# A change to a kernel

A Trainium2 kernel in Tile. Each change is traced through the code before it is run; then its result is given, and at the end why.

## The inputs

From the reference program:

~~~python
D_MODEL = 1024
BATCH = 1
SEQ = 1024
DEPTH = 1
CHUNK = 64
N_META = 16
D_MIX = D_MODEL
D_ATTN = D_MIX // 2
HEAD_DIM = 64
N_HEADS = D_ATTN // HEAD_DIM
D_POOL = D_MIX - D_ATTN
POOL_WINDOWS = (2, 4, 8, 16)
N_POOL_GROUPS = len(POOL_WINDOWS)
POOL_GROUP_DIM = D_POOL // N_POOL_GROUPS
D_IN = 3 * D_ATTN + N_HEADS + D_POOL
D_FF = ((8 * D_MODEL + 3 * 256 - 1) // (3 * 256)) * 256
Q_BLOCK = 128
EPS = 1e-6
kernel_name = "hymba_fox_poolformer_block"
_drawn_inputs = setup_inputs
def setup_inputs(seed: int = 0) -> dict:
    key = jax.random.key(seed)
    ks = jax.random.split(key, 16)
    x = jax.random.normal(ks[0], (BATCH, SEQ, D_MODEL), jnp.float32)
    meta_tokens = jax.random.normal(ks[1], (N_META, D_MODEL), jnp.float32)
    norm1_w = 1.0 + 0.05 * jax.random.normal(ks[2], (DEPTH, D_MODEL), jnp.float32)
    w_in = jax.random.normal(ks[3], (DEPTH, D_MODEL, D_IN), jnp.float32) * D_MODEL ** -0.5
    w_in = w_in.at[:, :, 3 * D_ATTN:3 * D_ATTN + N_HEADS].multiply(0.1)
    b_fgate = 2.0 + 2.0 * jax.random.uniform(ks[4], (DEPTH, N_HEADS), jnp.float32)
    q_norm_w = 1.0 + 0.05 * jax.random.normal(ks[5], (DEPTH, HEAD_DIM), jnp.float32)
    k_norm_w = 1.0 + 0.05 * jax.random.normal(ks[6], (DEPTH, HEAD_DIM), jnp.float32)
    w_pool = jax.random.normal(ks[7], (DEPTH, N_POOL_GROUPS, POOL_GROUP_DIM, POOL_GROUP_DIM),
                               jnp.float32) * POOL_GROUP_DIM ** -0.5
    pool_scale = 1.0 + 0.1 * jax.random.normal(ks[8], (DEPTH, D_POOL), jnp.float32)
    w_out = jax.random.normal(ks[9], (DEPTH, D_MIX, D_MODEL), jnp.float32) * D_MIX ** -0.5
    norm2_w = 1.0 + 0.05 * jax.random.normal(ks[10], (DEPTH, D_MODEL), jnp.float32)
    w_gate = jax.random.normal(ks[11], (DEPTH, D_MODEL, D_FF), jnp.float32) * D_MODEL ** -0.5
    w_up = jax.random.normal(ks[12], (DEPTH, D_MODEL, D_FF), jnp.float32) * D_MODEL ** -0.5
    w_down = jax.random.normal(ks[13], (DEPTH, D_FF, D_MODEL), jnp.float32) * D_FF ** -0.5
    return {"x": x, "meta_tokens": meta_tokens, "norm1_w": norm1_w, "w_in": w_in,
            "b_fgate": b_fgate, "q_norm_w": q_norm_w, "k_norm_w": k_norm_w,
            "w_pool": w_pool, "pool_scale": pool_scale, "w_out": w_out,
            "norm2_w": norm2_w, "w_gate": w_gate, "w_up": w_up, "w_down": w_down}
def setup_inputs(seed=0):
    import zlib
    import numpy as np
    out = dict(_drawn_inputs(seed))
    spreads = {}
    factors = {'q_norm_w': 6.835, 'k_norm_w': 6.639}
    for name, (base, spread) in spreads.items():
        noise = np.random.default_rng([zlib.crc32(name.encode()), seed]).standard_normal(out[name].shape)
        drawn = base * np.exp(spread * noise) if base else spread * noise
        out[name] = __import__('jax').numpy.asarray(drawn.astype(out[name].dtype))
    for name, factor in factors.items():
        out[name] = (out[name] * factor).astype(out[name].dtype)
    return out
~~~

## The kernel

This version passes the check below. Parts that the changes do not touch are left out, as marked.

~~~python
from contextlib import ExitStack
import concourse.bass as bass
import concourse.tile as tile
from concourse import mybir
from concourse._compat import with_exitstack
FT = mybir.dt.float32
FR = mybir.dt.float32r
AF = mybir.ActivationFunctionType
OP = mybir.AluOpType
AX = mybir.AxisListType
D = 1024
KT = D // 128
META = 16
SEQ = 1024
L = META + SEQ
NH = 8
HD = 64
NP = NH // 2
FF = 2816
NF = FF // 128
ST = 9
EPS = 1e-6
BIG = 1e30
CH3 = ((0, 348), (348, 346), (694, 346))
CHQ = ((16, 512), (528, 512))
PRE = 0
VC, VK = 768, 6
RA, LW = 10, 4
NB = (3, 6)
CW, KW, SW, W1 = 2, 2, 3, 3
TL = (2, 3)
NKEEP = 16
LL, LS = 4, 2
LA = 3
MAXN = {0: (2, 0, 0), 1: (0, 2, 2, 2, 2, 2, 2)}
SUBV = 2
MID = 1
AGE = 2
FILL = [0] * 8 + [14 / 40] * 8
@with_exitstack
def block_kernel(ctx, tc, hT, n1w, w_f, w_v, w_u, w_qk, b_f, qnw, knw, w_pool, pscale, w_out, n2w, w_g, w_up, w_d, outT):
    nc = tc.nc
    U = ctx.enter_context(tc.tile_pool(name="U", bufs=1))
    DR = ctx.enter_context(tc.tile_pool(name="DR", bufs=1, space=bass.MemoryType.DRAM))
    PSP = ctx.enter_context(tc.tile_pool(name="PSP", bufs=8, space=bass.MemoryType.PSUM))
    ctx.enter_context(tc.manual_schedule())
    NU, NHS, NAUX = 40, 12, 3
    cnt = [0]
    def nm(s):
        cnt[0] += 1
        return f"{s}_{cnt[0]}"
    def ut(cols, dt=FT, s="u"):
        return U.tile([128, cols], dt, tag="u", bufs=NU, padded_shape=None, name=nm(s))
    def hs(cols, dt=FT, s="h"):
        return U.tile([128, cols], dt, tag="hs", bufs=NHS, name=nm(s))
    def ps(s="ps"):
        return PSP.tile([128, 512], FT, tag="ps", name=nm(s))
    def const(shape, dt, s):
        return U.tile(shape, dt, name=s, bufs=1)
    def f(ap):
        return ap.bitcast(FT)
    mm = nc.tensor.matmul
    V, A, G = nc.vector, nc.scalar, nc.gpsimd
    def table(i):
        A.add_instruction(mybir.InstLoadActFuncSet(name=nc.get_next_instruction_name(), engine=mybir.EngineType.Activation,
                                                   act_func_set_id=i, ins=[], outs=[]))
    onesf = const([128, 128], FT, "onesf")
    G.memset(onesf, 1.0)
    identf = hs(128, FT, "identf")
    G.affine_select(identf, onesf, pattern=[[1, 128]], compare_op=OP.is_equal, fill=0.0, base=0, channel_multiplier=-1)
    ident = const([128, 128], FR, "ident")
    V.tensor_copy(ident, identf)
    ones = const([128, 128], FR, "ones")
    V.tensor_copy(ones, onesf)
    tri = const([128, 128], FT, "tri")
    G.affine_select(tri, onesf, pattern=[[1, 128]], compare_op=OP.is_ge, fill=0.0, base=0, channel_multiplier=-1)
    bones = const([128, 128], FR, "bones")
    G.memset(f(bones), 0.0)
    for i in range(2):
        V.tensor_copy(bones[64 * i:64 * i + 64, 64 * i:64 * i + 64], onesf[64 * i:64 * i + 64, 0:64])
    maskA = const([128, 128], FR, "maskA")
    maskf = hs(128, FT, "maskf")
    G.memset(maskf, 0.0)
    G.affine_select(maskf, maskf, pattern=[[1, 128]], compare_op=OP.is_ge, fill=-BIG, base=0, channel_multiplier=-1)
    V.tensor_copy(maskA, maskf)
    maskB = const([128, 512], FT, "maskB")
    G.memset(maskB, 0.0)
    G.affine_select(maskB[:, 384:], maskB[:, 384:], pattern=[[-1, 128]], compare_op=OP.is_ge, fill=-BIG, base=0, channel_multiplier=1)
    sel = const([16, 8], FT, "sel")
    V.tensor_copy(sel, onesf[:16, :8])
    G.affine_select(sel, sel, pattern=[[1, 8]], compare_op=OP.is_equal, fill=0.0, base=0, channel_multiplier=-1)
    sel2 = hs(8, FT, "sel2")
    G.affine_select(sel2[:16], onesf[:16, :8], pattern=[[1, 8]], compare_op=OP.is_equal, fill=0.0, base=8, channel_multiplier=-1)
    V.tensor_add(sel, sel, sel2[:16])
    n1 = const([128, KT], FT, "n1")
    n2 = const([128, KT], FT, "n2")
    qw = const([128, 1], FT, "qw")
    kw = const([128, 1], FT, "kw")
    psc = const([128, 4], FT, "psc")
    bfg = const([128, NH], FT, "bfg")
    nc.sync.dma_start(n1, n1w)
    def split_w(stage, cols, mk, he, le):
        h, l = mk(cols, FR, "wh"), mk(cols, FR, "wl")
        if he is A:
            A.activation(h, stage, AF.Copy)
        else:
            he.tensor_copy(h, stage)
        le.tensor_tensor(l, stage, f(h), op=OP.subtract)
        return h, l
    def load(src, cols, mk, eng=None):
        t = mk(cols, FT, "wst")
        (eng or nc.sync).dma_start(t, src)
        return t
    def aux(cols, dt=FT, s="ax"):
        return U.tile([128, cols], dt, tag="aux", bufs=NAUX, name=nm(s))
    def rsqrt_newton(g, t, tmp, e1=None):
        (e1 or V).tensor_tensor(tmp, t, g, op=OP.mult)
        V.scalar_tensor_tensor(tmp, tmp, -0.5, g, op0=OP.mult, op1=OP.mult)
        V.scalar_tensor_tensor(g, tmp, 1.5, g, op0=OP.add, op1=OP.mult)
    table(6)
    xh, xl = [], []
    sqacc = None
    wfs = const([128, KT, 16], FR, "wfs")
    fg_ps = [ps("fg") for _ in CH3]
    k0_ps = [ps("k0") for _ in CH3]
    wv = []
    def prep_v(i):
        s = load(w_v[:, 2 * i:2 * i + 2, :].rearrange("p k f -> p (k f)"), 1024, aux)
        h, l = ut(1024, FR, "wh"), ut(1024, FR, "wl")
        A.activation(h[:, :VC], s[:, :VC], AF.Copy)
        if VC < 1024:
            V.tensor_copy(h[:, VC:], s[:, VC:])
        V.tensor_tensor(l, s, f(h), op=OP.subtract)
        wv.append((h, l))
    wk0s = aux(1024, FT, "wk0s")
    wk0 = w_qk[1].rearrange("p k f -> p (k f)")
    wk0h, wk0l = ut(1024, FR, "wh"), ut(1024, FR, "wl")
    def wk0_split(W):
        A.activation(wk0h[:, W], wk0s[:, W], AF.Copy)
        V.tensor_tensor(wk0l[:, W], wk0s[:, W], f(wk0h)[:, W], op=OP.subtract)
    A.dma_start(wk0s[:, :128], wk0[:, :128])
    A.dma_start(wk0s[:, 128:], wk0[:, 128:])
    wf = hs(KT * 8, FT, "wf")
    A.dma_start(wf, w_f.rearrange("p k f -> p (k f)"))
    for k in range(KT):
        xs = ut(L, FT, "xs")
        if k == 0:
            for o, n in CH3:
                nc.sync.dma_start(xs[:, o:o + n], hT[:, 0, o:o + n])
        else:
            nc.sync.dma_start(xs, hT[:, k, :])
        if k == 0:
            wk0_split(slice(0, 128))
            wf3 = wf.rearrange("p (k f) -> p k f", k=KT)
        h, l = ut(L, FR, "xh"), ut(L, FR, "xl")
        for o, n in CH3 if k == 0 else [(0, L)]:
            A.activation(h[:, o:o + n], xs[:, o:o + n], AF.Copy, scale=n1[:, k:k + 1])
            V.scalar_tensor_tensor(l[:, o:o + n], xs[:, o:o + n], n1[:, k:k + 1], f(h)[:, o:o + n], op0=OP.mult, op1=OP.subtract)
            if k == 0 and o == 0:
                V.tensor_copy(wfs[:, :, 0:8], wf3)
                V.tensor_tensor(wfs[:, :, 8:16], wf3, f(wfs)[:, :, 0:8], op=OP.subtract)
        xh.append(h)
        xl.append(l)
        if k == 0:
            wk0_split(slice(128, 1024))
            sqacc = ut(L, FT, "sqacc")
            A.activation(sqacc, xs, AF.Square)
        else:
            sq = ut(L, FT, "sq")
            A.activation(sq, xs, AF.Square)
            G.tensor_tensor(sqacc, sqacc, sq, op=OP.add)
        s0, s1 = k == 0, k == KT - 1
        W = slice(128 * k, 128 * k + 128)
# ... lines 174 to 180 left out
        if k == 3:
            for t, src in ((n2, n2w), (psc, pscale), (bfg, bass.AP(tensor=b_f.tensor, offset=b_f.offset, ap=[[0, 128], [1, NH]]))):
                A.dma_start(t, src)
            for t, src in ((qw, qnw), (kw, knw)):
                for i in range(2):
                    A.dma_start(t[64 * i:64 * i + 64], src)
        if k >= VK:
            prep_v(k - VK)
    V.tensor_scalar(kw, kw, 8.0, None, op0=OP.mult)
# ... lines 190 to 192 left out
    for c, (o, n) in enumerate(CH3):
        A.activation(fgT[:16, o:o + n], fg_ps[c][:16, :n], AF.Copy)
    v32 = [ut(1024, FT, "v32") for _ in range(5)]
    rcol = const([128, ST], FT, "rcol")
    def v_mm(j):
        sz = min(128, L - 128 * j)
        T = slice(128 * j, 128 * j + sz)
        p = ps("v")
        for k in range(KT):
            vh, vl = wv[k // 2]
            W = slice(512 * (k % 2), 512 * (k % 2) + 512)
            mm(p[:sz], xh[k][:, T], vh[:, W], start=k == 0, stop=False)
            mm(p[:sz], xh[k][:, T], vl[:, W], start=False, stop=False)
            mm(p[:sz], xl[k][:, T], vh[:, W], start=False, stop=k == KT - 1)
        return p
    def v_evac(j, p):
        sz = min(128, L - 128 * j)
        A.activation(v32[j // 2][:sz, 512 * (j % 2):512 * (j % 2) + 512], p[:sz], AF.Copy, scale=rcol[:sz, j:j + 1])
    vp = v_mm(0)
    acch, accl = split_w(sqacc, L, ut, A, V)
# ... lines 213 to 216 left out
        sz = min(128, L - 128 * j)
# ... lines 218 to 225 left out
    A.activation(rcol, qcol, AF.Ln)
    A.activation(rcol, rcol, AF.Exp, scale=-0.5)
    rsqrt_newton(rcol, qcol, rtmp)
    for c, (o, n) in enumerate(CH3):
# ... lines 230 to 235 left out
    def qk_evac(p, n, cols, w, out):
        h, l, s = hs(n, FR, "sqh"), hs(n, FR, "sql"), hs(n, FT, "sq")
        A.activation(h, p[:, :n], AF.Square)
        A.activation(s, p[:, :n], AF.Square)
        V.tensor_tensor(l, s, f(h), op=OP.subtract)
        def rest():
# ... lines 242 to 246 left out
            A.activation(g, t, AF.Ln)
            A.activation(g, g, AF.Exp, scale=-0.5)
            G.tensor_tensor(s2, t, g, op=OP.mult)
            def last():
                V.scalar_tensor_tensor(s2, s2, -0.5, g, op0=OP.mult, op1=OP.mult)
                V.scalar_tensor_tensor(g, s2, 1.5, g, op0=OP.add, op1=OP.mult)
                V.scalar_tensor_tensor(out, p[:, :n], w, g, op0=OP.mult, op1=OP.mult)
            later.append(last)
        later.append(rest)
    def run_later(now):
        for g in now:
            g()
# ... lines 259 to 266 left out
    KAT = []
    def gates():
# ... lines 269 to 275 left out
        pz3 = pz[:, :72].rearrange("p (j h) -> p j h", h=8)
        V.tensor_tensor(z3[:, 0:8], pz3[:, 0:8], rcol[:, 0:8, None].to_broadcast([128, 8, 8]), op=OP.mult)
        V.tensor_tensor(z3[:16, 8:9], pz3[:16, 8:9], rcol[:16, 8:9, None].to_broadcast([16, 1, 8]), op=OP.mult)
        V.tensor_tensor(z3, z3, bfg[:, None, :].to_broadcast([128, ST, 8]), op=OP.add)
        mn, d = hs(72, FT, "mn"), hs(72, FT, "d")
        V.tensor_scalar(mn, z, 0.0, None, op0=OP.min)
        V.scalar_tensor_tensor(d, mn, 2.0, z, op0=OP.mult, op1=OP.subtract)
        A.activation(d, d, AF.Exp)
        table(5)
        A.activation(d, d, AF.Ln, bias=1.0)
        table(6)
        lf = hs(72, FT, "lf")
        V.tensor_tensor(lf, mn, d, op=OP.subtract)
        yield
        pl, pt = ps("cl"), ps("ct")
        mm(pl[:, :72], tri, lf, start=True, stop=True)
        mm(pt[:, :72], onesf, lf, start=True, stop=True)
        tot, pre = hs(72, FT, "tot"), hs(72, FT, "pre")
        A.activation(tot, pt[:, :72], AF.Copy)
        V.memset(pre[:, 0:8], 0.0)
        for j in range(1, ST):
# ... lines 297 to 299 left out
        c3 = cum.rearrange("p (j h) -> p j h", h=8)
        KAT.append(ut(L, FR, "kat"))
        kaf = hs(32 * ST, FR, "ka")
        ka4 = kaf.rearrange("p (j h e) -> p j h e", h=8, e=4)
        V.tensor_copy(ka4[:, :, :, 2:4], onesf[:, None, 0:16].to_broadcast([128, ST, 16]).rearrange("p j (h e) -> p j h e", e=2))
        V.tensor_scalar(ka4[:, :, :, 0:1], c3[:, :, :, None], -1.0, None, op0=OP.mult)
        V.scalar_tensor_tensor(ka4[:, :, :, 1:2], c3[:, :, :, None], -1.0, f(ka4)[:, :, :, 0:1], op0=OP.mult, op1=OP.subtract)
        yield
        pk = None
        for j in range(ST):
# ... lines 310 to 312 left out
            o = 128 * (j % 4)
            nc.tensor.transpose(pk.bitcast(FR)[:32, o:o + sz], kaf[:sz, 32 * j:32 * j + 32], ident[:sz, :sz])
            if j % 4 == 3 or j == ST - 1:
                A.activation(KAT[0][:32, 512 * (j // 4):512 * (j // 4) + o + sz], pk[:32, :o + sz], AF.Copy)
        yield
    order = [("q", 0)] + [(c, i) for i in range(1, NP - 1) for c in "kq"]
    order += [("u", g) for g in (3, 2, 1, 0)] + [("k", NP - 1), ("q", NP - 1)]
    staged = []
    def load_w(x):
        c, i = order[x]
        return load((w_u[i] if c == "u" else w_qk[2 * i + (c == "k")]).rearrange("p k f -> p (k f)"), 1024, aux)
    gt = gates()
    for j in range(2, ST):
# ... lines 326 to 330 left out
        if j == 2:
            A.activation(rb, qrow, AF.Ln)
            A.activation(rb, rb, AF.Exp, scale=-0.5)
            rtm = ut(L, FT, "rtm")
            rsqrt_newton(rb, qrow, rtm)
# ... lines 336 to 340 left out
    def proj_mm(w, o, n):
        wh, wl = w
        p = ps("pj")
        for k in range(KT):
            W = slice(128 * k, 128 * k + 128)
            mm(p[:, :n], wh[:, W], xh[k][:, o:o + n], start=k == 0, stop=False)
            mm(p[:, :n], wl[:, W], xh[k][:, o:o + n], start=False, stop=False)
            mm(p[:, :n], wh[:, W], xl[k][:, o:o + n], start=False, stop=k == KT - 1)
        return p
    pooled, late_u, psplit = [None] * 4, [], {}
    def pool(g, u):
        src = u
        for i in range(g + 1):
            w = 1 << i
            lo = 2 * w - 1
            dst = ut(L, FT, "uw")
            G.tensor_tensor(dst[:, lo:], src[:, lo:], src[:, lo - w:L - w], op=OP.add)
            src = dst
        pooled[g] = u[:, META:]
        def last():
            V.scalar_tensor_tensor(pooled[g], src[:, META:], 1.0 / (2 << g), pooled[g], op0=OP.mult, op1=OP.subtract)
        late_u.append(last)
    v_evac(ST - 1, vp)
    for x, (c, i) in enumerate(order):
        if x + 2 < len(order):
            staged.append(load_w(x + 2))
        if c == "u":
            t = ut(L, FT, "u")
        else:
            t = ut(L if c == "k" else SEQ, FT, c + "32")
            (k32 if c == "k" else q32)[i] = t
        if x + 1 == len(order):
            now, later[:] = later[:], []
# ... lines 374 to 377 left out
            for k in range(KT):
                W = slice(128 * k, 128 * k + 128)
# ... lines 380 to 393 left out
            break
        for o, n in CHQ if c == "q" else CH3:
            p = proj_mm(wcur, o, n)
            if o < 512 and n + o < 600 and x + 1 < len(order):
                wnext = split_w(staged.pop(0), 1024, ut, A, V)
            now, later[:] = later[:], []
            if o > 512 and late_u:
                late_u.pop(0)()
            if c == "u":
                V.tensor_tensor(t[:, o:o + n], p[:, :n], rb[:, o:o + n], op=OP.mult)
            else:
                a = o - META if c == "q" else o
                qk_evac(p, n, slice(o, o + n), kw if c == "k" else qw, t[:, a:a + n])
            run_later(now)
        if c == "u":
            pool(i, t)
        wcur = wnext
    mixp = [None] * 4
    def pool_map(g):
        ph, pl = psplit[g]
        h, l = ut(SEQ, FR, "mph"), ut(SEQ, FR, "mpl")
        W = slice(128 * g, 128 * g + 128)
        for b in range(2):
            S = slice(512 * b, 512 * b + 512)
            p = ps("pm")
            mm(p, wph[:, W], ph[:, S], start=True, stop=False)
            mm(p, wpl[:, W], ph[:, S], start=False, stop=False)
            mm(p, wph[:, W], pl[:, S], start=False, stop=True)
            A.activation(h[:, S], p, AF.Copy, scale=psc[:, g:g + 1])
            V.scalar_tensor_tensor(l[:, S], p, psc[:, g:g + 1], f(h)[:, S], op0=OP.mult, op1=OP.subtract)
        mixp[g] = (h, l)
    h2 = [None] * KT
    mixa = []
    def out_mm(mix, w, half):
        p = ps("o")
        S = slice(512 * half, 512 * half + 512)
        n = len(mix)
        for k in reversed(range(n)):
            h, l = mix[k]
            W = slice(128 * k, 128 * k + 128)
            mm(p, w[0][:, W], h[:, S], start=k == n - 1, stop=False)
            mm(p, w[1][:, W], h[:, S], start=False, stop=False)
            mm(p, w[0][:, W], l[:, S], start=False, stop=k == 0)
        return p
    fill_q = []
    split_done = []
    jobs = []
    def out_load(x):
        mix_of, ks, m, first = jobs[x]
        n = 128 * sum(k1 - k0 for k0, k1 in ks)
        s, o = (hs if n <= 512 else aux)(n, FT, "wos"), 0
        for k0, k1 in ks:
            nc.sync.dma_start(s[:, o:o + 128 * (k1 - k0)], w_out[m, :, k0:k1, :].rearrange("p k f -> p (k f)"))
            o += 128 * (k1 - k0)
        return s
    def h_load(x):
        if x < len(jobs) and jobs[x][3] and h2[jobs[x][2]] is None:
            h2[jobs[x][2]] = ut(SEQ, FT, "h2")
            nc.sync.dma_start(h2[jobs[x][2]], hT[:, jobs[x][2], META:])
    def out_split(s):
        n = s.shape[1]
        if n > 512:
            return split_w(s, n, aux, A, G)
        t = aux(2 * n, FR, "wo")
        h, l = t[:, :n], t[:, n:]
        A.activation(h, s, AF.Copy)
        G.tensor_tensor(l, s, f(h), op=OP.subtract)
        return h, l
    wo = {}
    def fill(n):
        while n and fill_q and fill_q[0][0] <= len(split_done):
            fill_q.pop(0)[1]()
            n -= 1
    def out_job(x, b, p=None):
        mix_of, ks, m, first = jobs[x]
        if b == 0:
            if x not in wo:
                wo[x] = out_split(out_load(x))
            for y in (x + 1, x + 2):
                if y < len(jobs) and y not in wo:
                    wo[y] = out_load(y)
            h_load(x)
            h_load(x + 1)
        p = out_mm(mix_of(), wo[x], b) if p is None else p
        S = slice(512 * b, 512 * b + 512)
        V.tensor_tensor(h2[m][:, S], p, h2[m][:, S], op=OP.add)
        if b == 1:
            wo.pop(x)
        elif x + 1 < len(jobs):
            wo[x + 1] = out_split(wo[x + 1])
    def out_fill(need, mix_of, ks, ms, first):
        for m in ms:
            x = len(jobs)
            jobs.append((mix_of, ks, m, first))
            fill_q.extend([(need, lambda x=x: out_job(x, 0)), (need, lambda x=x: out_job(x, 1))])
    vhb = []
    for i in range(2):
        vhb.append([ut(192 * nj, FR, "vh").rearrange("p (j c) -> p j c", c=192) for nj in (5, 4)])
        for t, nj in zip(vhb[i], (5, 4)):
            V.tensor_copy(t[:, :, 64:128], onesf[:, None, 0:64].to_broadcast([128, nj, 64]))
    Mc = [const([128, 4, 68], FR, f"Mc{i}") for i in range(2)]
    for t in Mc:
        G.memset(f(t), 0.0)
        V.tensor_copy(t[:, :, 64:66], onesf[:, 0:8].rearrange("p (a e) -> p a e", e=2))
    heads = {}
    SE = V
    def stack(h):
        q, k = q32[h // 2], k32[h // 2]
        dma = nc.sync.dma_start
        T, B = slice(0, 64), slice(64, 128)
        R, O = (T, B) if h % 2 == 0 else (B, T)
        t = []
        def start():
            t.extend([ut(SEQ, FR, "Q1"), ut(SEQ, FR, "Q2"), ut(L, FR, "K1"), ut(L, FR, "K2")])
            dma(f(t[1])[64:66], f(KAT[0])[4 * h + 2:4 * h + 4, :SEQ])
            dma(f(t[3])[64:68], f(KAT[0])[4 * h:4 * h + 4])
        def kc(o, n):
            C = slice(o, o + n)
            A.activation(t[2][R, C], k[R, C], AF.Copy)
            dma(f(t[3])[T, C], f(t[2])[R, C])
            if h % 2:
                dma(f(t[2])[T, C], f(t[2])[B, C])
        def qc(o, n):
            C = slice(o, o + n)
            A.activation(t[0][R, C], q[R, C], AF.Copy)
            dma(f(t[0])[O, C], f(t[0])[R, C])
        def ql(o, n):
            C = slice(o, o + n)
            SE.tensor_tensor(t[1][T, C], q[R, C], f(t[0])[R, C], op=OP.subtract)
        def kl(o, n):
            C = slice(o, o + n)
            SE.tensor_tensor(t[2][B, C], k[R, C], f(t[2])[R, C], op=OP.subtract)
            if o:
                heads[h] = tuple(t)
        bg.extend([start, lambda: kc(0, 520), lambda: kc(520, 520), lambda: qc(0, 512), lambda: qc(512, 512),
                   lambda: ql(0, 512), lambda: kl(0, 520), lambda: ql(512, 512), lambda: kl(520, 520)])
    def vsplit(h):
        for j, a, e in ((0, 0, 2), (2, 0, 2), (4, 0, 1), (5, 1, 2), (6, 0, 2), (8, 0, 1)):
            def piece(j=j, a=a, e=e):
                sz = min(128, L - 128 * j)
                src = v32[j // 2].rearrange("p (a c) -> p a c", c=512)[:sz, a:e, 64 * h:64 * h + 64]
                t, J = vhb[h % 2][j // 5], slice(j % 5, j % 5 + e - a)
                A.activation(t[:sz, J, 0:64], src, AF.Copy)
                G.tensor_tensor(t[:sz, J, 128:192], src, f(t)[:sz, J, 0:64], op=OP.subtract)
            bg.append(piece)
    bg = []
    def background(n):
        while n and bg:
            bg.pop(0)()
            n -= 1
    mparts = {}
    def mx_steps(h, b):
        Q1, Q2, K1, K2 = heads[h]
        mp = U.tile([128, 4, 3], FT, tag="mp", bufs=3, name=nm("mp"))
        mparts[h, b] = mp
        V.memset(mp, -3e38)
        steps = []
        for a in range(4):
            i = 4 * b + a
            T = slice(128 * i, 128 * i + 128)
            Ls = META + 128 * (i + 1)
            nch = -(-Ls // 512)
            sizes = {1: [Ls], 2: [Ls // 2] * 2, 3: [348, 346, 346]}[nch]
            o = 0
            for c, n in enumerate(sizes):
                def step(T=T, o=o, n=n, a=a, c=c, last=c == nch - 1):
                    p = ps("s")
                    mm(p[:, :n], Q1[:, T], K1[:, o:o + n], start=True, stop=False)
                    mm(p[:, :n], Q2[0:66, T], K2[0:66, o:o + n], start=False, stop=True)
                    if last:
                        V.tensor_tensor_reduce(p[:, :n], p[:, :n], maskB[:, 512 - n:], 1.0, -3e38, OP.add, OP.max,
                                               accum_out=mp[:, a, c:c + 1])
                    else:
                        V.tensor_reduce(mp[:, a, c:c + 1], p[:, :n], op=OP.max, axis=AX.X)
                steps.append(step)
                o += n
        return steps
    mcount = [0]
    def mt(h, b):
        Q2 = heads[h][1]
        mc = Mc[mcount[0] % 2]
        mcount[0] += 1
        mx = U.tile([128, 4], FT, tag="mx", bufs=3, name=nm("mx"))
        V.tensor_reduce(mx, mparts[h, b], op=OP.max, axis=AX.X)
        V.tensor_scalar(mc[:, :, 66:67], mx[:, :, None], -1.0, None, op0=OP.mult)
        V.scalar_tensor_tensor(mc[:, :, 67:68], mx[:, :, None], -1.0, f(mc)[:, :, 66:67], op0=OP.mult, op1=OP.subtract)
        def fin():
            p = ps("mt")
            for a in range(4):
                nc.tensor.transpose(p.bitcast(FR)[:68, 128 * a:128 * a + 128], mc[:, a, :], ident)
            A.activation(Q2[64:68, 512 * b:512 * b + 512], p[64:68], AF.Copy)
        return fin
    a32 = {}
    def sp_steps(h, b):
        Q1, Q2, K1, K2 = heads[h]
        vb = vhb[h % 2]
        last_j = 4 if b == 0 else ST - 1
        state = {}
        def cols_of(j):
            lo = 128 * j - META - 512 * b
            return lo, max(lo, 0)
        def front(js, g):
            p = ps("st")
            p32, ph = ut(512, FT, "p32"), hs(512, FR, "ph")
            g["p32"], g["ph"], g["parts"] = p32, ph, []
            o = 0
            for j in js:
                sz = min(128, L - 128 * j)
                lo, c0 = cols_of(j)
                n = 512 - c0
                T, F = slice(128 * j, 128 * j + sz), slice(512 * b + c0, 512 * b + 512)
                x0 = c0 - lo
                nx = min(n, 128 - x0)
                mm(p[:sz, o:o + n], K1[:, T], Q1[:, F], start=True, stop=False)
                if nx > 0:
                    mm(p[:sz, o:o + nx], ident[:sz, :sz], maskA[:sz, x0:x0 + nx], start=False, stop=False)
                mm(p[:sz, o:o + n], K2[:68, T], Q2[:68, F], start=False, stop=True)
                if g["parts"] and g["parts"][-1][0] == sz:
                    g["parts"][-1][2] = o + n
                else:
                    g["parts"].append([sz, o, o + n])
                o += n
            for sz, o0, o1 in g["parts"]:
                A.activation(ph[:sz, o0:o1], p[:sz, o0:o1], AF.Exp)
                A.activation(p32[:sz, o0:o1], p[:sz, o0:o1], AF.Exp)
        def mid(g, sub):
            ph, pl, p32 = g["ph"], hs(512, FR, "pl"), g["p32"]
            g["P"] = ph, pl
            for sz, o0, o1 in g["parts"]:
                sub.tensor_tensor(pl[:sz, o0:o1], p32[:sz, o0:o1], f(ph)[:sz, o0:o1], op=OP.subtract)
        def back(js, g):
            if js[0] == 0:
                state["pv"] = ps("pv")
            pv = state["pv"]
            ph, pl = g["P"]
            o = 0
            for j in js:
                sz = min(128, L - 128 * j)
                lo, c0 = cols_of(j)
                n = 512 - c0
                v = vb[j // 5][:sz, j % 5]
                mm(pv[:, c0:], v[:, 0:128], ph[:sz, o:o + n], start=j == 0, stop=False)
                mm(pv[:64, c0:], v[:, 128:192], ph[:sz, o:o + n], start=False, stop=False)
                mm(pv[:, c0:], v[:, 0:128], pl[:sz, o:o + n], start=False, stop=j == last_j)
                o += n
        N, Dn = slice(0, 64), slice(64, 128)
        def end_a():
            pv = state["pv"]
            r = state["r"] = ut(512, FT, "r")
            A.activation(r[Dn], pv[Dn], AF.Ln)
            A.activation(r[Dn], r[Dn], AF.Exp, scale=-1.0)
        def end_b():
            pv, r = state["pv"], state["r"]
            if h % 2 == 0 and b == 0:
                a32[h // 2] = ut(SEQ, FT, "a32")
            V.tensor_tensor(pv[Dn], pv[Dn], r[Dn], op=OP.mult)
            V.scalar_tensor_tensor(r[N], pv[Dn], 2.0, r[Dn], op0=OP.subtract, op1=OP.mult)
            E = slice(64 * (h % 2), 64 * (h % 2) + 64)
            V.scalar_tensor_tensor(a32[h // 2][E, 512 * b:512 * b + 512], pv[N], -1.0, r[N], op0=OP.mult, op1=OP.mult)
            if h % 2:
                if b == 0:
                    mixa.append((ut(SEQ, FR, "mh"), ut(SEQ, FR, "ml")))
                mh, ml = mixa[h // 2]
                S = slice(512 * b, 512 * b + 512)
                def piece():
                    A.activation(mh[:, S], a32[h // 2][:, S], AF.Copy)
                    (V if h == NH - 1 else G).tensor_tensor(ml[:, S], a32[h // 2][:, S], f(mh)[:, S], op=OP.subtract)
                bg.extend([piece] + [lambda: None] * 6 + [lambda: split_done.append(h)])
        groups = ((0,), (1,), (2, 3, 4)) if b == 0 else ((0,), (1,), (2,), (3,), (4,), (5,), (6, 7, 8))
        out = []
        for x, js in enumerate(groups):
            g = {}
            out.append((lambda js=js, g=g: front(js, g), lambda sub, g=g: mid(g, sub), lambda js=js, g=g: back(js, g),
                        (end_a, end_b) if x == len(groups) - 1 else None))
        return out
    units = [(h, b) for h in range(NH) for b in range(2)]
    out_fill(0, lambda: mixp, ((4, 8),), range(0, 8), True)
    wo0 = out_load(0)
    out_fill(4, lambda: mixa[0:2], ((0, 2),), range(0, 8), False)
    wo[0] = out_split(wo0)
    h_load(0)
    wo[1] = out_load(1)
    for g in (3, 2, 1, 0):
        pool_map(g)
    stack(0)
    for x in range(2):
        fill(1)
        background(3)
        now, later[:] = later[:], []
        run_later(now)
    background(4)
    vsplit(0)
    for _ in range(7):
        fill(1)
        background(2)
    stack(1)
    for s in mx_steps(*units[0]):
        s()
        background(2)
    fin = mt(*units[0])
    fill(2)
    fin()
    acc = [None, None]
    wc = []
    def wc_prep(i):
        s = hs(512, FT, "wos")
        nc.sync.dma_start(s.rearrange("p (m c) -> p m c", m=2), w_out[2 * i:2 * i + 2, :, 2:4, :].rearrange("m p k f -> p m (k f)"))
        t = ut(1024, FR, "wc")
        A.activation(t[:, :512], s, AF.Copy)
        G.tensor_tensor(t[:, 512:], s, f(t)[:, :512], op=OP.subtract)
        for m in range(2):
            wc.append((t[:, 256 * m:256 * m + 256], t[:, 512 + 256 * m:768 + 256 * m]))
    def c_job(m, b):
        p = out_mm(mixa[2:4], wc[m], b)
        S = slice(512 * b, 512 * b + 512)
        V.tensor_tensor(h2[m][:, S], p, h2[m][:, S], op=OP.add)
        sq = hs(512, FT, "sq2")
        A.activation(sq, h2[m][:, S], AF.Square)
        if m == 0:
            acc[b] = sq
        else:
            G.tensor_tensor(acc[b], acc[b], sq, op=OP.add)
    def spill(ms, b):
        for m in ms:
            nc.sync.dma_start(h2d[m][:, 512 * b:512 * b + 512], h2[m][:, 512 * b:512 * b + 512])
    h2d = [DR.tile([128, SEQ], FT, name=f"h2d{m}") for m in range(KT)]
    r2 = [None, None]
    comb = {}
    def norm2(b):
        st = {}
        def n_a():
            st["a"] = split_w(acc[b], 512, hs, A, V)
        def n_b():
            ah, al = st["a"]
            p, st["t"] = ps("n2"), hs(512, FT, "t2")
            mm(p, ones, ah, start=True, stop=False)
            mm(p, ones, al, start=False, stop=True)
            V.tensor_scalar(st["t"], p, 1.0 / D, EPS, op0=OP.mult, op1=OP.add)
        def n_c():
            r2[b] = hs(512, FT, "r2")
            A.activation(r2[b], st["t"], AF.Ln)
            A.activation(r2[b], r2[b], AF.Exp, scale=-0.5)
        def n_d():
            rsqrt_newton(r2[b], st["t"], hs(512, FT, "tm2"))
        return [n_a, n_b, n_c, n_d]
    def x_half(k, b):
        S = slice(512 * b, 512 * b + 512)
        V.scalar_tensor_tensor(h2[k][:, S], h2[k][:, S], n2[:, k:k + 1], r2[b], op0=OP.mult, op1=OP.mult)
    def x_split(name, k, src, e):
        c = ut(1024, FR, "cb")
        comb.setdefault(name, [None] * 4)[k] = c
        A.activation(c[:, :512], src, AF.Copy)
        dl.append((name, lambda: e.tensor_tensor(c[:, 512:], src, f(c)[:, :512], op=OP.subtract)))
    def x_pieces(b):
        def one(k):
            if k < KT:
                x_half(k, b)
            if k:
                x_split(f"B{k // 5 + 1}{b + 1}", (k - 1) % 4, h2[k - 1][:, 512 * b:512 * b + 512], SE2[k - 1])
        return [(("X", b, k - 1), lambda k=k: one(k)) for k in range(KT + 1)]
    pq, dl = [], []
    def work(n):
        while n and (pq or dl):
            now, dl[:] = dl[:], []
            if pq:
                pq.pop(0)[1]()
            for _, g in now:
                g()
            n -= 1
    def need(tag, name):
        while tag and any(t == tag for t, _ in pq):
            work(1)
        for x in [x for x in dl if x[0] == name]:
            x[1]()
            dl.remove(x)
    def norm_pieces(b, n):
        g = norm2(b)
        pq.append((None, g[0]))
        pq.extend([(None, lambda: None)] * n + [(None, x) for x in g[1:]])
    for m in range(KT):
        fill_q.extend([(7, lambda m=m: c_job(m, 0)), (7, lambda: work(1))])
    def first_half():
        spill(range(KT), 0)
        norm_pieces(0, NB[0])
        pq.extend(x_pieces(0))
# ... lines 779 to 782 left out
    def max_next(k):
        while k:
            if not mq:
                if not ahead or ahead[0][0] not in heads:
                    return
                u = ahead.pop(0)
                mq.extend((u, x) for x in mx_steps(*u))
            u, x = mq.pop(0)
            x()
            if not mq:
                fins.append((u, mt(*u), step))
            k -= 1
# ... lines 795 to 798 left out
    def finish(age):
        while fins and fins[0][2] <= step - age:
            u, g, _ = fins.pop(0)
            g()
            ready.add(u)
    behind, mids, ends = [], [], []
    def drain(to):
        while len(behind) > to:
            g, e = behind.pop(0)
            for m in mids:
                m(V)
            mids.clear()
            g()
            if e:
                e[0]()
                ends.append(e[1])
    hidd = [DR.tile([128, SEQ], FT, name=f"hidd{i}") for i in range(NF)]
    NPR = NF // 2
    SEQ7 = (1, 2, 6, 7, 5, 3, 4)
    BOF = {1: "B11", 2: "B21", 3: "B22", 4: "T4", 5: "T1", 6: "T2", 7: "T3"}
# ... lines 819 to 826 left out
    DROP = range(NKEEP, NF - TL[0])
# ... lines 828 to 830 left out
    def d_ahead(x):
        while dnext[0] < len(dseq) and dnext[0] <= x + LL:
            r, ft = dseq[dnext[0]]
            wraw[r, ft] = load(w_d[ft, :, 512 * r:512 * r + 512], 512, hs)
            if r == 0 or ft in DROP:
                hraw[r, ft] = load(hidd[ft], SEQ, aux)
            dnext[0] += 1
        while dnext[1] < len(dseq) and dnext[1] <= x + LS:
            r, ft = dseq[dnext[1]]
            if (r, ft) in hraw:
                hid[ft] = split_w(hraw.pop((r, ft)), SEQ, ut, A, V)
            s, t = wraw.pop((r, ft)), ut(1024, FR, "wd")
            A.activation(t[:, :512], s, AF.Copy)
            G.tensor_tensor(t[:, 512:], s, f(t)[:, :512], op=OP.subtract)
            wd[r, ft] = t
            dnext[1] += 1
    ws, gate, waiting = {}, {}, []
    WE, UE, XE, SE2 = (V, V, G), G, (V, G, V, G), (V,) * 8
    W0E = {11: V, 12: V, 21: V, 22: G}
    def w_raw(i, u):
        src = (w_up if u else w_g)[i].rearrange("p a k f -> p (a k f)")
        d = ws[i, u] = {"raw": [load(src[:, 1024 * a:1024 * a + 1024], 1024, ut) for a in range(2)], "s": {}}
        r = d["raw"]
        d["A"] = {11: r[0][:, :512], 12: r[0][:, 512:], 21: r[1][:, :512], 22: r[1][:, 512:]}
    w0 = {}
    def w0_load():
        for u in range(2):
            w_raw(0, u)
    def w0_prep(u, n):
        t = w0[u, n] = ut(1024, FR, "w0")
        src = ws[0, u]["A"][n]
        A.activation(t[:, :512], src, AF.Copy)
        dl.append((("w0", n), lambda: W0E[n].tensor_tensor(t[:, 512:], src, f(t)[:, :512], op=OP.subtract)))
    def w_prep(x):
        i, u, j = stream[x]
        d = ws[i, u]
        B = d["A"]
        E = WE[x % len(WE)]
# ... lines 869 to 873 left out
        if j == 3:
            G.tensor_tensor(B[12], B[12], B[11], op=OP.subtract)
        src = B[{1: 11, 2: 12, 6: 11, 7: 21, 5: "s1", 3: 12, 4: 22}[j]]
        t = ut(1024, FR, "ws")
        A.activation(t[:, :512], src, AF.Copy)
        E.tensor_tensor(t[:, 512:], src, f(t)[:, :512], op=OP.subtract)
        d["s"][j] = t
    def product(x):
        i, u, j = stream[x]
        w, p = ws[i, u]["s"].pop(j), ps("gu")
        for k in range(4):
            W, Wl = slice(128 * k, 128 * k + 128), slice(512 + 128 * k, 640 + 128 * k)
            c = comb[BOF[j]][k]
            mm(p, w[:, W], c[:, :512], start=k == 0, stop=False)
            mm(p, w[:, Wl], c[:, :512], start=False, stop=False)
            mm(p, w[:, W], c[:, 512:], start=False, stop=k == 3)
        return p
    def block(i, u, a, b, t, p=None):
        if u == 0:
            t = hs(512, FT, "eg") if t is None else t
            A.activation(t, t if p is None else p, AF.Silu)
            gate[i, a, b] = t
            return
        g = gate.pop((i, a, b))
        t = g if t is None else t
        (UE if p is None else V).tensor_tensor(t, t if p is None else p, g, op=OP.mult)
        waiting.append((2 * i + a, b, t))
    def stores():
        for ft, b, t in waiting:
            A.dma_start(hidd[ft][:, 512 * b:512 * b + 512], t)
        waiting.clear()
    def evac(x, p):
        i, u, j = stream[x]
        d = ws[i, u]
        def tt(out, other):
            V.tensor_tensor(out, p, other, op=OP.add)
        if j == 1:
            d["x"] = hs(512, FT, "ex")
            A.activation(d["x"], p, AF.Copy)
        elif j == 2:
            t = hs(512, FT, "e11")
# ... lines 915 to 926 left out
        elif j == 3:
            tt(d["x"], d["x"])
            block(i, u, 0, 1, d["x"])
        else:
            tt(d["u3"], d["u3"])
            block(i, u, 1, 0, d["u3"])
            ws.pop((i, u))
    raws = []
    for e in stream:
        if e[:2] not in raws:
            raws.append(e[:2])
    first = {e: next(x for x, y in enumerate(stream) if y[:2] == e) for e in raws}
    done_prep = [0]
    def w_ahead(x):
        while raws and first[raws[0]] <= x + RA:
            w_raw(*raws.pop(0))
        while done_prep[0] < len(stream) and done_prep[0] <= x + LW:
            w_prep(done_prep[0])
            done_prep[0] += 1
    T2s = []
    def t_pieces():
        lo, hi = slice(0, 512), slice(512, 1024)
        out = []
        def one(k):
            if k < 4:
                a, c = h2[k], h2[k + 4]
                V.tensor_tensor(a[:, lo], a[:, hi], a[:, lo], op=OP.subtract)
                T2s.append(hs(512, FT, "T2"))
                V.tensor_tensor(T2s[k], c[:, hi], a[:, lo], op=OP.subtract)
            if k:
                a, c = h2[k - 1], h2[k + 3]
                x_split("T2", k - 1, T2s[k - 1], V)
                G.tensor_tensor(a[:, hi], c[:, hi], a[:, hi], op=OP.subtract)
                G.tensor_tensor(c[:, lo], c[:, lo], T2s[k - 1], op=OP.subtract)
        for k in range(5):
            out.append(("T2", lambda k=k: one(k)))
        for name, o, S in (("T3", 0, hi), ("T1", 0, lo), ("T4", 4, lo)):
            for k in range(4):
                out.append((name, lambda k=k, o=o, S=S, name=name: x_split(name, k, h2[k + o][:, S], XE[k])))
        return out
    for n, (h, b) in enumerate(units):
        while (h, b) not in ready:
            if any(u == (h, b) for u, _, _ in fins):
                finish(0)
            else:
                max_next(1)
        if b == 0 and 0 < h < NH - 1:
            stack(h + 1)
        if (h, b) == (NH - 1, 0):
            bg.extend([lambda i=i: wc_prep(i) for i in range(4)])
        if (h, b) == (NH - 1, 1):
            bg.append(w0_load)
            pq.extend((None, lambda u=u, n=n: w0_prep(u, n)) for n in (11, 12, 21, 22) for u in range(2))
        if b == 1 and h + 1 < NH:
            background(99)
            vsplit(h + 1)
        for x, (front, mid, back, end) in enumerate(sp_steps(h, b)):
# ... lines 984 to 988 left out
            if len(mids) > MID:
                mids.pop(0)(V if step % SUBV == 0 else G)
            max_next(MAXN[b][x])
            for e in now:
# ... lines 993 to 1020 left out
    for b in range(2):
        banks = [[ps("gu") for a in range(2)] for u in range(2)]
        for k in range(KT):
# ... lines 1024 to 1033 left out
            work(KW)
            if b and k >= W1:
                w_ahead(k - KT)
        for u in range(2):
# ... lines 1038 to 1056 left out
    for r in range(2):
        order, tl = plan[r]
        pb = {(m, b): ps("d") for m in range(4) for b in range(2)}
        def part(fs, m, b):
            S = slice(512 * b, 512 * b + 512)
            for ft in fs:
                (h, l), w = hid[ft], wd[r, ft]
                W, Wl = slice(128 * m, 128 * m + 128), slice(512 + 128 * m, 640 + 128 * m)
                s0, s1 = ft == order[0], ft == order[-1]
                mm(pb[m, b], w[:, W], h[:, S], start=s0, stop=False)
                mm(pb[m, b], w[:, Wl], h[:, S], start=False, stop=False)
                mm(pb[m, b], w[:, W], l[:, S], start=False, stop=s1)
        def leave(ft):
            wd.pop((r, ft))
            if r or ft in DROP:
                hid.pop(ft)
# ... lines 1073 to 1093 left out
def kernel(**inputs):
# ... lines 1095 to 1098 left out
    def cols(w, n):
        return w.reshape(-1, 128, n, 128).transpose(2, 1, 0, 3)
    def pairs(w):
        return w.reshape(2, 4, 128, NF // 2, 2, 128).transpose(3, 2, 4, 0, 1, 5).reshape(NF // 2, 128, 4, 4, 128)
    hT = np.concatenate([a["meta_tokens"], a["x"][0]], axis=0).T.reshape(KT, 128, L).transpose(1, 0, 2)
    w_in = a["w_in"][0]
# ... lines 1105 to 1126 left out
    for name, x in arrays.items():
        x = np.ascontiguousarray(x)
        feed[f"in_{name}"] = x
        args.append(nc.dram_tensor(f"in_{name}", x.shape, mybir.dt.from_np(x.dtype), kind="ExternalInput").ap())
    args.append(nc.dram_tensor("outT", (KT, 128, SEQ), FT, kind="ExternalOutput").ap())
# ... lines 1132 to 1134 left out
    out = r.results[0]["outT"].reshape(D, SEQ)
    return np.ascontiguousarray(out.T)[None]
~~~

## The check

Each version is built for the chip and then run in the instruction-level simulator with its race detector on. The run must end, and the outputs must be finite and agree with the reference within bounds. A version can fail by a data race, a semaphore race, a deadlock, NaN or inf, wrong values, a read of memory that it has not written, or a refusal by the build. The simulator fills memory that was never written with NaN and refuses most reads of bytes that still belong to an earlier tile. Tile gives a tile its slot at its first write; tiles of one tag take their slots in the order in which the code first writes them, while other ready work may be reordered; a deadlock over slots is found when the kernel is built.

## Change 1, to the kernel above

~~~diff
--- before.py
+++ after.py
@@ -35,6 +35,7 @@
 MAXN = {0: (2, 0, 0), 1: (0, 2, 2, 2, 2, 2, 2)}
 SUBV = 2
 MID = 1
+ND, DIRECT = 2, (0, 1, 2, 3)
 AGE = 2
 FILL = [0] * 8 + [14 / 40] * 8
 @with_exitstack
@@ -491,6 +492,8 @@
         vhb.append([ut(192 * nj, FR, "vh").rearrange("p (j c) -> p j c", c=192) for nj in (5, 4)])
         for t, nj in zip(vhb[i], (5, 4)):
             V.tensor_copy(t[:, :, 64:128], onesf[:, None, 0:64].to_broadcast([128, nj, 64]))
+    vd = ut(1024, FT, "vd").rearrange("p (i j c) -> p i j c", i=2, j=4)
+    V.tensor_copy(vd[:, :, :, 64:128], onesf[:, None, 0:64].to_broadcast([128, 8, 64]).rearrange("p (i j) c -> p i j c", i=2))
     Mc = [const([128, 4, 68], FR, f"Mc{i}") for i in range(2)]
     for t in Mc:
         G.memset(f(t), 0.0)
@@ -533,6 +536,10 @@
                 sz = min(128, L - 128 * j)
                 src = v32[j // 2].rearrange("p (a c) -> p a c", c=512)[:sz, a:e, 64 * h:64 * h + 64]
                 t, J = vhb[h % 2][j // 5], slice(j % 5, j % 5 + e - a)
+                if h in DIRECT and j < ND:
+                    A.activation(vd[:, h % 2, j:j + 2, 0:64], src, AF.Copy)
+                    if j < 2:
+                        return
                 A.activation(t[:sz, J, 0:64], src, AF.Copy)
                 G.tensor_tensor(t[:sz, J, 128:192], src, f(t)[:sz, J, 0:64], op=OP.subtract)
             bg.append(piece)
@@ -592,9 +599,11 @@
         def cols_of(j):
             lo = 128 * j - META - 512 * b
             return lo, max(lo, 0)
+        def direct(js):
+            return h in DIRECT and js[-1] < ND
         def front(js, g):
             p = ps("st")
-            p32, ph = ut(512, FT, "p32"), hs(512, FR, "ph")
+            p32, ph = ut(512, FT, "p32"), None if direct(js) else hs(512, FR, "ph")
             g["p32"], g["ph"], g["parts"] = p32, ph, []
             o = 0
             for j in js:
@@ -614,9 +623,12 @@
                     g["parts"].append([sz, o, o + n])
                 o += n
             for sz, o0, o1 in g["parts"]:
-                A.activation(ph[:sz, o0:o1], p[:sz, o0:o1], AF.Exp)
+                if ph is not None:
+                    A.activation(ph[:sz, o0:o1], p[:sz, o0:o1], AF.Exp)
                 A.activation(p32[:sz, o0:o1], p[:sz, o0:o1], AF.Exp)
         def mid(g, sub):
+            if g["ph"] is None:
+                return
             ph, pl, p32 = g["ph"], hs(512, FR, "pl"), g["p32"]
             g["P"] = ph, pl
             for sz, o0, o1 in g["parts"]:
@@ -625,6 +637,11 @@
             if js[0] == 0:
                 state["pv"] = ps("pv")
             pv = state["pv"]
+            if g["ph"] is None:
+                j, = js
+                lo, c0 = cols_of(j)
+                mm(pv[:, c0:], vd[:, h % 2, j], g["p32"][:, :512 - c0], start=j == 0, stop=False)
+                return
             ph, pl = g["P"]
             o = 0
             for j in js:
~~~

### Trace

1. Hunks in order.
   - Constants `ND, DIRECT = 2, (0, 1, 2, 3)`.
   - New tile `vd`, 1024 fp32 columns, tag "u", viewed `[128, 2, 4, 128]`. Its columns 64:128 are set to one.
   - `vsplit`: for heads 0 to 3, piece j=0 writes `vd` and returns before `vhb`.
   - `front`: groups (0,) and (1,) of heads 0 to 3 get no `ph` (tag "hs") and no first Exp.
   - `mid`: returns for those groups.
   - `back`: one fp32 matmul from `vd` and `p32` into `pv` replaces three.

2. Shapes of the `vd` write. Pieces with `j < ND` are only j=0 (a=0, e=2); the next has j=2. `src` is `[128, 2, 64]` from `v32[0]`, and `vd[:, h % 2, 0:2, 0:64]` is `[128, 2, 64]`. The ones copy broadcasts `[128, 8, 64]`, split as 2 by 4, into `[128, 2, 4, 64]`. Both shapes agree. Indices j=2,3 of `vd` keep columns 0:64 unwritten; does anything read them? `direct(js)` needs `js[-1] < 2`, so `back` reads only j=0 and j=1.

3. Are `vhb` blocks 0 and 1 read unwritten? For heads 0 to 3 only groups with js of 2 or more reach `vb[j // 5][:sz, j % 5]`. Head 4 is not in `DIRECT`, so its piece j=0 writes blocks 0 and 1 of `vhb[0]` first; head 5 does so for `vhb[1]`. No hole appears.

4. `p32` coverage. With b=0, j=0: lo=-16, c0=0, n=512. With j=1: lo=112, c0=112, n=400. With b=1, both have c0=0. `parts` is `[128, 0, n]`, and the read is `g["p32"][:, :512 - c0]`, exactly n columns on 128 rows. Every byte read has been written by the Exp.

5. Arithmetic and PSUM flags. `vd` rows times `p32` give the numerator on output rows 0:64 and the sum on 64:128, as the hi/lo split approximated. Both operands are fp32, the same class as `mm(pl[:, :72], tri, lf, ...)`. j=0 carries `start=True` over all 512 columns and 128 partitions; later matmuls accumulate. The Trainium skill's PSUM page says a matmul without `first_mm` adds where the bit is set, so the sum is right. `stop` still comes at `last_j` through the old branch.

6. Reuse of `vd[:, h % 2]`. `vsplit(h + 1)` is queued at b=1 of head h and writes the other parity, last read by head h-1. The accesses are to a tracked tile, so the write waits for the older matmul reads. In `mid`, the early return leaves `g["P"]` unset, but the direct branch of `back` returns before reading it.

7. Slots of tag "u": NU=40, and the diff leaves it. What is live while `stack(1)` runs? Before it, fills number 2 + 7 = 9, so the ninth is job 4 with b=0. Its `h_load(x + 1)` loads `h2[5]`, giving six `h2` tiles. Also live:
   - `v32` 5, read until the last head's `vsplit`.
   - `q32` 4 and `k32` 4: pair 0 is still read by `stack(1)`, the others later.
   - `vhb` 4 and `KAT` 1.
   - `mixp` 8, read by jobs up to 7.
   - Head 0's Q1, Q2, K1, K2: 4.

   The sum is 6+5+8+4+1+8+4 = 36. Head 1 adds Q2 and K2 (`start`), K1 (`kc`) and Q1 (`qc`): 40. Before the change this is exactly NU.

8. With `vd` the same point needs 41. `vd` was first written ahead of these tiles and stays live to head 3. So Q1 of head 1, first written by `A.activation(t[0][R, C], q[R, C], AF.Copy)`, waits for a release. Which tile can release? `q32[0]` is read by `qc` and `ql` of head 1, both of which need Q1. `k32[0]` ends with `kl(520, 520)`, queued on V behind `ql(0, 512)` and `ql(512, 512)`, which read Q1. `mixp` needs jobs 4 to 7, and the weight splits for jobs 6 and 7 are queued on A behind this write. Head 0's tiles need later `p32` tiles. Under `tc.manual_schedule()` with V in code order, this closes a cycle.

9. Can reordering break it? If `kl` may pass `ql` on V, `k32[0]` is freed, because `kl` needs only K1. That would move the shortage on, not remove it. After `fill(2)` loads `h2[6]` and pair 0 is gone, the old sum is 5+6+4+1+8+7+8 = 39, and `vd` makes it 40 before any `p32`. `h2[7]` then needs one more.

10. The change also lengthens `p32` lives. It used to be freed after `mid`; in direct groups it is now held until `back`, which `behind` delays. Two such tiles can be pending.

11. A disagreement: by the count in step 9, the old code with `r` and `a32` together reaches 41 in the first unit. The unit loop is partly left out (984 to 988, 993 to 1020), so fills or drains there may alter that later count. It cannot be settled from print, and it lowers trust in the totals. Step 7 lies wholly before that loop.

12. Weighing. Values, coverage and accumulation close by the lines above. The slot shortage is met first: one long-lived tile of tag "u" added where the printed code already fills 40, with longer `p32` lives on top. The forecast is a slot deadlock found at build, held with moderate confidence because of step 11.

Verdict before the run: it deadlocks (chance of passing: 36 in 100).

### Result

The version deadlocked.

~~~text
DeadlockException: Deadlock detected!
Tile Q1_387_2236 (needed by I-2252, InstActivation from kernel.py::521) is waiting for a slot of tag 'u' of pool 'U' (bufs=40); all of that tag's slots are held by K1_355_2037, K1_389_2238, K2_356_2038, K2_390_2239, Q1_353_2035, Q2_354_2036, Q2_388_2237, h2_331_1954, h2_350_2016, h2_367_2095, h2_372_2137, h2_377_2176, h2_382_2211, k32_140_865, k32_188_1099, k32_277_1710, k32_73_440, kat_110_642, mph_333_1958, mph_337_1972, mph_341_1986, mph_345_2000, mpl_334_1959, mpl_338_1973, mpl_342_1987, mpl_346_2001, q32_124_777, q32_168_1004, q32_216_1238, q32_300_1832, v32_59_362, v32_60_363, v32_61_364 [cut]
If the tiles on a line above must be live at the same time, raise bufs= for their tag or give some of them another tag.
  line 1149, in kernel: with tile.TileContext(nc) as tc:
~~~

## Trying a fix

Steps 7 and 8: `Q1_387_2236` is their 41st tile, refused by `bufs=40`; the list is cut before `vd`. Only j=0,1 are read, so `vd` fits the unused columns 512:1024 of `v32[4]`. Step 10's longer `p32` hold moves to the dropped `ph` place.

~~~diff
--- before.py
+++ after.py
@@ -493,6 +493,6 @@
         for t, nj in zip(vhb[i], (5, 4)):
             V.tensor_copy(t[:, :, 64:128], onesf[:, None, 0:64].to_broadcast([128, nj, 64]))
-    vd = ut(1024, FT, "vd").rearrange("p (i j c) -> p i j c", i=2, j=4)
-    V.tensor_copy(vd[:, :, :, 64:128], onesf[:, None, 0:64].to_broadcast([128, 8, 64]).rearrange("p (i j) c -> p i j c", i=2))
+    vd = v32[4][:, 512:1024].rearrange("p (i j c) -> p i j c", i=2, j=2)
+    V.tensor_copy(vd[:, :, :, 64:128], onesf[:, None, 0:64].to_broadcast([128, 4, 64]).rearrange("p (i j) c -> p i j c", i=2))
     Mc = [const([128, 4, 68], FR, f"Mc{i}") for i in range(2)]
     for t in Mc:
@@ -604,5 +604,5 @@
         def front(js, g):
             p = ps("st")
-            p32, ph = ut(512, FT, "p32"), None if direct(js) else hs(512, FR, "ph")
+            p32, ph = (hs(512, FT, "p32"), None) if direct(js) else (ut(512, FT, "p32"), hs(512, FR, "ph"))
             g["p32"], g["ph"], g["parts"] = p32, ph, []
             o = 0
~~~

Tag "u" gains no tile, and direct groups no longer take `p32` there. In "hs" one tile lives from `front` to `back`, as `ph` did, and `pl` is gone. Space is unchanged: two parities, two blocks and 128 columns fill 512 columns, while `vsplit` reads only columns 0:512 of `v32[4]`. The risks left are left-out uses of that tile and fp32 and fp32r matmuls mixed in one accumulation. A pass is likely. Chance of passing: 84 in 100.

The patched version passed the check.

The run confirms that the build finds slots for every tile and that the values agree within the bounds, fp32 and fp32r matmuls in one accumulation included; the patched version was not run on a chip. The patch cures the fault and keeps the whole change. It gives up the spare blocks j=2,3 of `vd`, so a larger `ND` no longer fits. The move of `vd` was not run without the move of `p32` to "hs", so the need for the second is not proven.

## Why change 1 failed

A first write to a full tag waits until some holder's last access is done. If each of those accesses comes after the waiting write in the order the build keeps, it stops with a deadlock. Before the change, the last tile of head 1's stack took the last free slot, and the reads that release pair 0 followed.

On a chip. The build stops while the instructions are being ordered, so no program exists and nothing reaches a chip.

The trace in hindsight. Steps 7 and 8 decided it; their count and holders hold. Step 9 recounts to 39 and then 40, but its reordered case was not run. Steps 10 and 11 leaned on left-out lines of the unit loop. The first kernel passed with 40 slots, so the 41 of step 11 cannot all have been live there; what frees a slot at that point is not printed. The patched version takes the longer `p32` lives of step 10 out of tag "u", so its run does not test whether they alone would have failed.

To carry over. When a change adds a long-lived tile to a shared tag, count the live tiles of that tag along the code order. Where the count with the new tile exceeds `bufs`, check whether any holder's last access can run before the first write that waits. If none can, give the tile another place, for example unused columns in a tile that lives at least as long.
